# A change to a kernel

A Trainium2 kernel in Tile. Each change is traced through the code before it is run; then its result is given, and at the end why.

## The inputs

From the reference program:

~~~python
D_MODEL = 1024
BATCH = 1
SEQ = 256
DEPTH = 2
N_META = 16
MIX_WIDTH = 512
N_BRANCH = 3
N_Q_HEADS = 8
N_KV_HEADS = 2
HEAD_DIM = 64
Q_GROUP = N_Q_HEADS // N_KV_HEADS
WINDOW = 128
BLOCK = 128
ROPE_THETA = 10000.0
SSM_GROUP_SIZE = 16
SSM_GROUPS = MIX_WIDTH // SSM_GROUP_SIZE
SSM_STATE = 64
DT_MIN = 1e-3
DT_MAX = 1e-1
POOL_WINDOWS = (2, 4, 8, 16)
POOL_GROUP = MIX_WIDTH // len(POOL_WINDOWS)
D_FF = 4 * D_MODEL
EPS = 1e-6
NEG_INF = -1e30
Q_W = N_Q_HEADS * HEAD_DIM
KV_W = N_KV_HEADS * HEAD_DIM
OFF_Q = 0
OFF_K = OFF_Q + Q_W
OFF_V = OFF_K + KV_W
OFF_SSM = OFF_V + KV_W
OFF_POOL = OFF_SSM + MIX_WIDTH
OFF_GATE = OFF_POOL + MIX_WIDTH
D_IN = OFF_GATE + N_BRANCH * D_MODEL
kernel_name = "hybrid_gated_swa_s5_pool_encoder"
~~~

The reference program's inputs, by name, type and shape:

~~~text
x: float32 [1, 256, 1024]
meta_tokens: float32 [16, 1024]
norm_mix: float32 [2, 1024]
w_in: float32 [2, 1024, 4864]
attn_sink: float32 [2, 8]
ssm_lam_re: float32 [2, 2, 32, 64]
ssm_lam_im: float32 [2, 2, 32, 64]
ssm_log_dt: float32 [2, 2, 32]
ssm_b_re: float32 [2, 2, 32, 64, 16]
ssm_b_im: float32 [2, 2, 32, 64, 16]
ssm_c_re: float32 [2, 2, 32, 16, 64]
ssm_c_im: float32 [2, 2, 32, 16, 64]
ssm_d: float32 [2, 512]
ssm_glu_w: float32 [2, 512, 512]
ssm_glu_b: float32 [2, 512]
pool_w: float32 [2, 4, 128, 128]
pool_scale: float32 [2, 512]
w_branch: float32 [2, 3, 512, 1024]
w_out: float32 [2, 1024, 1024]
norm_mlp: float32 [2, 1024]
w_up: float32 [2, 1024, 4096]
w_down: float32 [2, 4096, 1024]
norm_final: float32 [1024]
~~~

## The kernel

This version passes the check below. Parts that the changes do not touch are left out, as marked.

~~~python
import math
from contextlib import ExitStack
import numpy as np
import concourse.bass as bass
import concourse.tile as tile
from concourse import mybir
from concourse._compat import with_exitstack
F32 = mybir.dt.float32
F32R = mybir.dt.float32r
I32 = mybir.dt.int32
AF = mybir.ActivationFunctionType
ALU = mybir.AluOpType
PSUM = bass.MemoryType.PSUM
DRAM = bass.MemoryType.DRAM
P = 128
D = 1024
KT = 8
NT = 272
NM = 16
DEPTH = 2
G = 32
LG = DEPTH * G
T = 4
C = NT // T
HC = C // 2
EPS = 1e-6
MAGIC = 12582912.0
# ... lines 28 to 33 left out
BOOST = 10.0
STEPS = 0
CAP = 1.0
FLAG = 16
LAGT = 1
# ... lines 39 to 42 left out
LAGP = 3
# ... lines 44 to 47 left out
SLAG = 1
ULAG = 3
LAGH = 2
TAIL = 3
AHEAD = 3
SPLIT = 2
WARM = 5
TB = 5
WINDOWS = (2, 4, 8, 16)
TWO_PI = 6.283185
EXP_C = (0.0013814601844534258, 0.008368715218959944, 0.04166838788830009, 0.1666652064534539,
         0.4999999344869878, 1.0)
SIN_C = (-0.00019517298882327887, 0.008332178145231697, -0.16666654943681816)
COS_C = (2.4438451419793905e-05, -0.0013887367514012659, 0.04166664686640138, -0.5)
C_ID, C_ONE, C_J, C_EDGE, C_MASK, C_MMETA = 0, 128, 256, 291, 355, 899
C_W = 1171
B_B, B_C, B_M, B_COS, B_SIN, B_RHO = 0, 1024, 2304, 2560, 2840, 3120
B_W = 3392
def _r(ap):
    return ap.bitcast(F32R)
@with_exitstack
def encoder(ctx: ExitStack, tc: tile.TileContext, a: dict, out: bass.AP):
    nc = tc.nc
    V, S, PO, SY = nc.vector, nc.scalar, nc.gpsimd, nc.sync
    late = []
    class TE:
        @staticmethod
        def matmul(*args, **kw):
            i = nc.tensor.matmul(*args, **kw)
            return tc.keep_in_program_order(i) if late else i
        @staticmethod
        def transpose(*args, **kw):
            i = nc.tensor.transpose(*args, **kw)
            return tc.keep_in_program_order(i) if late else i
    cp = ctx.enter_context(tc.tile_pool(name="cp", bufs=1))
    wp = ctx.enter_context(tc.tile_pool(name="wp", bufs=1))
    sp = ctx.enter_context(tc.tile_pool(name="sp", bufs=1))
    pm = ctx.enter_context(tc.tile_pool(name="pm", bufs=1, space=PSUM))
    dp = ctx.enter_context(tc.tile_pool(name="dp", bufs=1, space=DRAM))
    h = cp.tile([P, KT, NT], F32, name="h")
    xh = cp.tile([P, KT, NT], F32, name="xh")
    xl = cp.tile([P, KT, NT], F32, name="xl")
    consts = cp.tile([P, C_W], F32, name="consts")
    vecs = cp.tile([P, 76], F32, name="vecs")
    ident = consts[:, C_ID : C_ID + P]
    ones = consts[:, C_ONE : C_ONE + P]
    jtab = consts[:, C_J : C_J + HC + 1]
    def gain(n, k):
        return vecs[:, n * KT + k : n * KT + k + 1]
    def glu_b(l, m):
        return vecs[:, 40 + 4 * l + m : 41 + 4 * l + m]
    def pscale(l, m):
        return vecs[:, 48 + 4 * l + m : 49 + 4 * l + m]
    def slots(i, name):
        return cp.tile([P, 8, NT], F32, tag=f"slots{i}", name=name, bufs=1)
    ys = {}
    def ybuf(b, t):
        return ys[b][:, t, :], ys[b][:, 4 + t, :]
    def mm_tile(name):
        return pm.tile([P, 512], F32, tag="mm", name=name, bufs=3)
    def aux_tile(name):
        return pm.tile([P, 512], F32, tag="aux", name=name, bufs=2)
    def tmp(name):
        return sp.tile([P, NT], F32, tag="tmp", name=name, bufs=TB)
# ... lines 112 to 114 left out
    def plan(ap, split=True):
        chunks.append((ap, split))
        return len(chunks) - 1
    WHOLE = {(0, 0), (0, 2)}
    raws = []
    def need(i, pinned=False):
        for j in range(len(raws), min(i + AHEAD + 1, len(chunks))):
            raws.append(wp.tile([P, 8, P], F32, tag="raw", name=f"raw{j}", bufs=3))
            SY.dma_start(raws[j][:, : chunks[j][0].shape[1], :], chunks[j][0])
        for j in range(len(made), min(i + SPLIT + 1, len(chunks))):
            hi, lo = None, raws[j]
            if chunks[j][1]:
                hi = wp.tile([P, 8, P], F32, tag="hi", name=f"hi{j}", bufs=3)
                lo = wp.tile([P, 8, P], F32, tag="lo", name=f"lo{j}", bufs=3)
# ... lines 129 to 137 left out
    def whole(i):
        need(i)
        return made[i]
    def first_need(k):
        need(k - SPLIT, pinned=True)
    def product(ps, ws, xs, start=True, stop=True):
        n = len(ws)
        for i, ((wh, wl), (xa, xb)) in enumerate(zip(ws, xs)):
            TE.matmul(ps, _r(wh), _r(xa), start=start and i == 0, stop=False)
            TE.matmul(ps, _r(wh), _r(xb), start=False, stop=False)
            TE.matmul(ps, _r(wl), _r(xa), start=False, stop=stop and i == n - 1)
    ORDER = ((0, 1, 2, 3), (2, 3, 0, 1))
    plans = {}
    for l in range(DEPTH):
        plans[l, "in"] = [plan(a["w_in"][l, m]) for m in (*ORDER[l], *range(4, 11))]
        plans[l, "pool"] = plan(a["pool_w"][l], split=False)
# ... lines 154 to 184 left out
        def __init__(self, gen, rate, first=False):
            self.gen, self.rate, self.wait, self.credit = gen, rate, 0, 0.0
            side.insert(0 if first else len(side), self)
        def step(self):
            late.append(1)
            try:
                cost, self.wait = next(self.gen)
                self.credit -= cost
            except StopIteration:
                side.remove(self)
            late.pop()
        def run(self, rate):
            self.wait -= 1
            self.credit = min(self.credit + rate, max(rate, CAP))
            while self in side and self.wait <= 0 and self.credit > 0:
                self.step()
        def finish(self):
            while self in side:
                self.step()
    def pump(boost=0.0):
        for e in list(side):
            e.run(boost or e.rate)
    def first_pumps(after):
        with tc.issue_after(after):
            for _ in range(STEPS):
                pump()
    ssq = cp.tile([P, NT], F32, name="ssq")
    def squares(k, t0):
        hk = h[:, k, t0:]
        if k == 0:
            S.activation(ssq[:, t0:], hk, AF.Square)
        else:
            sq = tmp(f"sq{k}")
            S.activation(sq[:, t0:], hk, AF.Square)
            if k == KT - 1:
                return sq
            V.tensor_add(ssq[:, t0:], ssq[:, t0:], sq[:, t0:])
    def feed(n, k, t0):
        hk = h[:, k, t0:]
        S.activation(_r(xh[:, k, t0:]), hk, AF.Copy, scale=gain(n, k))
        V.scalar_tensor_tensor(
            _r(xl[:, k, t0:]), hk, gain(n, k), xh[:, k, t0:], ALU.mult, ALU.subtract
        )
        return squares(k, t0)
    eps = cp.tile([P, 1], F32, name="eps")
    PO.memset(eps, EPS)
    S.activation(ssq[:, 0:1], eps, AF.Abs_reciprocal_sqrt)
    def stats(name, t0, parts=None):
        parts = parts or [ssq]
        ps = aux_tile(f"ss_{name}")[:, t0:NT]
        for i, p_ in enumerate(parts):
            TE.matmul(ps, ones, p_[:, t0:], start=i == 0, stop=i == len(parts) - 1)
        y = sp.tile([P, NT], F32, tag="rstd", name=f"rstd_{name}", bufs=2)
        x, t = tmp(f"nx_{name}")[:, t0:], tmp(f"nt_{name}")[:, t0:]
        yy = y[:, t0:]
        S.activation(yy, ps, AF.Abs_reciprocal_sqrt, scale=1.0 / D, bias=eps)
# ... lines 241 to 247 left out
        return y, ia.ins, iv.ins
    par = {}
    space = []
    def st(n=1):
        k = next(k for k, (_, o) in enumerate(space) if o + n * G <= _.shape[1])
        t_, o = space[k]
        space[k] = (t_, o + n * G)
        t_ = t_[:, o : o + n * G]
        return t_ if n == 1 else t_.rearrange("p (n g) -> p n g", n=n)
# ... lines 257 to 269 left out
        V.tensor_tensor(k, k, k1, ALU.subtract)
        for q in (k1, k):
            V.tensor_scalar(q, q, 127.0, 8388608.0, ALU.add, ALU.mult)
            V.tensor_copy(e.bitcast(I32), q)
            V.tensor_tensor(p, p, e, ALU.mult)
        return p
    def twice(c, s, co, so, w):
        V.scalar_tensor_tensor(so, s, 2.0, c, ALU.mult, ALU.mult)
        V.scalar_tensor_tensor(w, s, -2.0, s, ALU.mult, ALU.mult)
        V.tensor_scalar(co, w, 1.0, None, ALU.add)
    lams = {}
    def params_load(l, eng):
        if l == 0:
            space[:] = [(slots(3, "scratch").rearrange("p s n -> p (s n)"), 0)]
        else:
            space[:] = [
                (sp.tile([P, 1024], F32, tag=f"b{i}", name=f"scratch{i}", bufs=1), 0) for i in (1, 2)
            ]
        lams[l] = st(3)
        eng.dma_start(lams[l], a["lam"][l])
    def ssm_params(l):
        if l not in lams:
            params_load(l, SY)
        lam = lams[l]
        lr, li = lam[:, 0], lam[:, 1]
        m5 = st(5)
        mt = m5[:, 1:]
        if not par:
            par.update(
                f4=cp.tile([P, G], F32, name="f4"),
                f=cp.tile([P, 2, G], F32, name="f"),
                f2=cp.tile([P, 2, 8, 2, 4], F32, name="f2"),
                gt=cp.tile([P, 2, 4, 4, 2, 8], F32, name="gt"),
                bz=cp.tile([P, 2, 8, 48], F32, name="bz"),
                ub=cp.tile([P, 2, 4, 2, C], F32, name="ub"),
                rhos=cp.tile([P, DEPTH, G], F32, name="rhos"),
            )
            PO.memset(par["bz"], 0.0)
            PO.memset(par["ub"], 0.0)
        f4, f, f2, gt = par["f4"], par["f"], par["f2"], par["gt"]
        rho = par["rhos"][:, l]
        dt = exp_acc(lam[:, 2])
        yield 3.0, 0
        x, th = st(), st()
        V.tensor_tensor(x, lr, dt, ALU.mult)
        V.tensor_tensor(th, li, dt, ALU.mult)
        mag = exp_acc(x)
        V.tensor_copy(mt[:, 2], mag)
        V.tensor_tensor(mt[:, 1], mag, mag, ALU.mult)
        V.tensor_tensor(mt[:, 0], mt[:, 1], mag, ALU.mult)
        V.memset(mt[:, 3], 1.0)
        V.tensor_tensor(m5[:, 0], mt[:, 1], mt[:, 1], ALU.mult)
        S.activation(rho, m5[:, 0], AF.Copy)
        yield 3.0, 0
        k, z, s_, c_, w = st(), st(), st(), st(), st()
        V.tensor_scalar(k, th, 1.0 / (2 * math.pi), MAGIC, ALU.mult, ALU.add)
        V.tensor_scalar(k, k, -MAGIC, None, ALU.add)
        c1 = 6.28125
        c2 = float(np.round((2 * math.pi - c1) * 2**22) / 2**22)
        for c in (c1, c2, 2 * math.pi - c1 - c2):
            V.scalar_tensor_tensor(th, k, -c, th, ALU.mult, ALU.add)
        V.tensor_scalar(f4, th, 4.0 / (2 * math.pi), None, ALU.mult)
        V.tensor_scalar(k, f4, MAGIC, -MAGIC, ALU.add, ALU.add)
        V.tensor_tensor(f4, f4, k, ALU.subtract)
        V.tensor_scalar(th, th, 0.25, None, ALU.mult)
        V.tensor_tensor(z, th, th, ALU.mult)
        V.tensor_scalar(s_, z, SIN_C[0], None, ALU.mult)
        for d in SIN_C[1:]:
            V.scalar_tensor_tensor(s_, s_, d, z, ALU.add, ALU.mult)
        V.scalar_tensor_tensor(s_, s_, 1.0, th, ALU.add, ALU.mult)
        V.tensor_scalar(c_, z, COS_C[0], None, ALU.mult)
# ... lines 341 to 343 left out
        yield 3.0, 0
        ct, sn = st(4), st(4)
        s2, c2_ = st(), st()
        twice(c_, s_, c2_, s2, w)
        twice(c2_, s2, ct[:, 0], sn[:, 0], w)
        twice(ct[:, 0], sn[:, 0], ct[:, 1], sn[:, 1], w)
        twice(ct[:, 1], sn[:, 1], ct[:, 3], sn[:, 3], w)
        V.tensor_tensor(ct[:, 2], ct[:, 1], ct[:, 0], ALU.mult)
        V.tensor_tensor(w, sn[:, 1], sn[:, 0], ALU.mult)
        V.tensor_tensor(ct[:, 2], ct[:, 2], w, ALU.subtract)
        V.tensor_tensor(sn[:, 2], sn[:, 1], ct[:, 0], ALU.mult)
        V.tensor_tensor(w, ct[:, 1], sn[:, 0], ALU.mult)
        V.tensor_tensor(sn[:, 2], sn[:, 2], w, ALU.add)
        yield 2.0, 0
        ar, ai, den = st(), st(), st()
        V.tensor_tensor(ar, mag, ct[:, 0], ALU.mult)
        V.tensor_scalar(ar, ar, -1.0, None, ALU.add)
        V.tensor_tensor(ai, mag, sn[:, 0], ALU.mult)
# ... lines 362 to 373 left out
        ffd = dp.tile([P, 2, P], F32, name=f"ffd{l}")
        ff = st(8).rearrange("p (c s) g -> p c s g", c=2)
        us = [st(8).rearrange("p (c s) g -> p c s g", c=2) for _ in range(2)]
        for x, tr, fx in ((us[0], ct, f), (us[1], sn, f[:, ::-1])):
            V.tensor_tensor(
                x, tr.unsqueeze(1).to_broadcast([P, 2, 4, G]), fx.unsqueeze(2).to_broadcast([P, 2, 4, G]), ALU.mult
            )
        for ri in range(2):
# ... lines 382 to 392 left out
        yield 2.0, FLAG
        ps = aux_tile(f"fft{l}")
        fs = temp(f"fs{l}")[:, : 2 * P]
        for ri in range(2):
            TE.transpose(
                ps[:, ri * P : (ri + 1) * P], ff[:, ri].rearrange("p s g -> p (s g)"), ident
            )
        S.activation(fs, ps[:, : 2 * P], AF.Copy)
        S.dma_start(ffd.rearrange("p c n -> p (c n)"), fs)
        par["ffd", l] = ffd
        yield 0.2, 0
        for lo in (0, 64):
            r_ = slice(lo, lo + 64)
            for ri, tr in ((0, ct), (1, sn)):
                o = gt[r_, ri] if lo == 0 else gt[r_, ri, ::-1]
                i0, i1 = (x[r_].rearrange("p e (q g) -> p e q g", q=4) for x in (m5[:, 3::-1], tr))
                V.tensor_tensor(o[:, :, :, 0], i0, i1, ALU.mult)
        for ri, sg in ((0, -1.0), (1, 1.0)):
            S.activation(gt[:, ri, :, :, 1], gt[:, ri, :, :, 0], AF.Copy, scale=sg)
        yield 1.0, 0
    def temp(name):
        return sp.tile([P, 2 * NT], F32, tag="te", name=name, bufs=3)
    prepared = {}
    def prepare(l, q, bun):
        g0 = 8 * q
        nm = f"{l}_{q}"
        f2, bz, gt = par["f2"], par["bz"], par["gt"]
        b1 = sp.tile([P, 1024], F32, tag="b1", name=f"b1{nm}", bufs=1)
        b2 = sp.tile([P, 1024], F32, tag="b2", name=f"b2{nm}", bufs=1)
        cc = sp.tile([P, 384], F32, tag="cc", name=f"cc{nm}", bufs=1)
        bc = sp.tile([P, 256], F32, tag="bc", name=f"bc{nm}", bufs=1)
        fd = par["ffd", l].rearrange("(s q b r) c n -> q b s (r c n)", s=T, q=4, b=2)
        SY.dma_start(cc, a["c_col"][l, q])
        SY.dma_start(bc, a["b_col"][l, q])
        for b in range(2):
            r_ = slice(64 * b, 64 * b + 64)
            SY.dma_start(b1[r_], a["b_row"][l, q, b].unsqueeze(1).to_broadcast([16, T, 1024]))
        for b in range(2):
            r_ = slice(64 * b, 64 * b + 64)
            SY.dma_start(b2[r_], fd[q, b].unsqueeze(0).to_broadcast([16, T, 1024]))
        ang, rr = temp(f"an{nm}")[:, :280], temp(f"rr{nm}")[:, :280]
        av = ang.rearrange("p (g j) -> p g j", g=8)
        f4 = par["f4"][:, g0 : g0 + 8].unsqueeze(2).to_broadcast([P, 8, HC + 1])
        V.tensor_tensor(av, f4, jtab.unsqueeze(1).to_broadcast([P, 8, HC + 1]), ALU.mult)
        V.tensor_scalar(rr, ang, MAGIC, -MAGIC, ALU.add, ALU.add)
        V.tensor_tensor(ang, ang, rr, ALU.subtract)
        S.activation(bun[:, B_SIN : B_SIN + 280], ang, AF.Sin, scale=TWO_PI)
        S.activation(rr, ang, AF.Sin, scale=TWO_PI / 2)
        S.activation(rr, rr, AF.Square)
        S.activation(bun[:, B_COS : B_COS + 280], rr, AF.Copy, scale=-2.0, bias=1.0)
        rho = bun[:, B_RHO : B_RHO + 272].rearrange("p (g j) -> p g j", g=8)
        rh = par["rhos"][:, l, g0 : g0 + 8].unsqueeze(2).to_broadcast([P, 8, HC])
        S.activation(rho, rh, AF.Copy)
        PO.memset(rho[:, :, 0], 0.0)
        yield 1.0, 0
        cv = cc.rearrange("p (x n) -> p x n", n=16)
        cs = bun[:, B_C : B_C + 1280].rearrange("p (c g m) -> p c g m", c=2, g=8)
        cg = bun[:, B_C : B_C + 1280].rearrange("p (x e n) -> p x e n", x=16, e=5)
        S.activation(cg[:, 0:8, 0], cv[:, 0:8], AF.Copy)
        S.activation(cg[:, 8:, 0], cv[:, 8:16], AF.Copy, scale=-1.0)
        ge = [
            gt[:, x, :, q].rearrange("p e c g -> p (c g) e").unsqueeze(3).to_broadcast([P, 16, 4, 16])
            for x in range(2)
        ]
        ce = [cv[:, 8 * x : 8 * x + 16].unsqueeze(2).to_broadcast([P, 16, 4, 16]) for x in range(2)]
        te = bun[:, B_B : B_B + 1024].rearrange("p (x e n) -> p x e n", x=16, e=4)
        o = cg[:, :, 1:]
        V.tensor_tensor(o, ce[0], ge[0], ALU.mult)
        yield 1.2, 0
        V.tensor_tensor(te, ce[1], ge[1], ALU.mult)
        V.tensor_tensor(o, o, te, ALU.subtract)
        yield 2.4, 0
        b1v, b2v = (x.rearrange("p (r c n) -> p r c n", r=4, c=2) for x in (b1, b2))
        bm = bun[:, B_B : B_B + 1024].rearrange("p (r c n) -> p r c n", r=4, c=2)
        bv = bc.rearrange("p (h x n) -> p h x n", h=2, x=8)
        dd = sp.tile([16, 8, 16], F32, tag="dd", name=f"dd{nm}", bufs=1)
        V.tensor_tensor(
            dd, dvec[:, l * G + g0 : l * G + g0 + 8].unsqueeze(2).to_broadcast([16, 8, 16]),
            ident[0:16, 0:16].unsqueeze(1).to_broadcast([16, 8, 16]), ALU.mult,
        )
        td = dp.tile([16, 8, 7, 16], F32, name=f"td{nm}")
        for hb in range(2):
            gs = slice(4 * hb, 4 * hb + 4)
            tq = temp(f"tq{nm}{hb}")
            V.tensor_tensor(
                tq[:, :256].rearrange("p (x y n) -> p x y n", x=2, y=8),
                bv[:, hb].unsqueeze(1).to_broadcast([P, 2, 8, 16]),
                f2[:, :, 2 * q + hb].rearrange("p x c g -> p x (c g)").unsqueeze(3).to_broadcast([P, 2, 8, 16]),
                ALU.mult,
            )
            tv = tq[:, :256].rearrange("p (x c g n) -> p x c g n", x=2, c=2, g=4)
            bt = tq[:, 256:384].rearrange("p (c g n) -> p c g n", c=2, g=4)
            V.tensor_tensor(bt, tv[:, 0], tv[:, 1, ::-1], ALU.add)
            S.activation(bz[0:64, :, gs, 0:16], bt[0:64], AF.Copy)
            S.activation(bz[64:, :, gs, 32:48], bt[64:], AF.Copy)
            c = hb
            te = temp(f"tm{nm}{c}")[:, :512]
            tv = te.rearrange("p (r n) -> p r n", r=4)
            o = bm[:, :, c]
            V.tensor_tensor(o, b1v[:, :, c], b2v[:, :, 0], ALU.mult)
            V.tensor_tensor(tv, b1v[:, :, 1 - c], b2v[:, :, 1], ALU.mult)
            V.tensor_tensor(o, o, tv, ALU.add if c else ALU.subtract)
            yield 2.7, LAGT if hb else 0
        ps = aux_tile(f"tp{nm}")
        for gl in range(4):
            for c in range(2):
                for hb in range(2):
                    g = 4 * hb + gl
                    TE.matmul(
                        ps[64 * hb : 64 * hb + 48, gl * 80 : gl * 80 + 80], bz[:, c, g, :], cs[:, c, g, :],
                        start=c == 0, stop=c == 1,
                    )
        pv = ps[:, :320].rearrange("p (g e n) -> p g e n", g=4, e=5)
        for hb in range(2):
            gs = slice(4 * hb, 4 * hb + 4)
            fw, bw = pv[64 * hb : 64 * hb + 16], pv[64 * hb + 32 : 64 * hb + 48]
            tz = temp(f"td{nm}{hb}")[0:16, :448].rearrange("p (g e n) -> p g e n", g=4, e=7)
            S.activation(tz[:, :, 3:7], fw[:, :, 0:4], AF.Copy)
            S.activation(tz[:, :, 0:3], bw[:, :, 2:5], AF.Copy)
            V.tensor_tensor(dd[:, gs], bw[:, :, 0], dd[:, gs], ALU.add)
            V.tensor_tensor(tz[:, :, 3], tz[:, :, 3], dd[:, gs], ALU.add)
            SY.dma_start(td[:, gs], tz)
        yield 0.5, 0
        mv = bun[:, B_M : B_M + 256].rearrange("(b q s) (r n) -> b s q r n", b=2, s=T, r=4)
        tw = td.rearrange("q (r b) e n -> b q r (e n)", b=2)
        for b in range(2):
            for s in range(T):
                SY.dma_start(mv[b, s], tw[b, :, :, 16 * s : 16 * s + 64])
        prepared[l, q] = True
        yield 0.1, 0
    def bundle(name):
        return sp.tile([P, B_W], F32, tag="bun", name=name, bufs=2)
    bund = dp.tile([2, P, B_W], F32, name="bund")
    dvec = cp.tile([16, LG], F32, name="dvec")
    SY.dma_start(dvec, a["d_vec"])
    PIECES = ((0, B_C), (B_C, B_M), (B_M, B_W))
    buns = {}
    def prep(l):
        yield from ssm_params(l)
        for q in range(4):
            while l == 0 and q >= 2 and q - 2 not in scanned:
                yield 0.0, 1
            bun = bundle(f"b{l}{q}")
            yield from prepare(l, q, bun)
            if l == 0 or q >= 2:
                buns[l, q] = bun
            else:
                for o, e in PIECES:
                    SY.dma_start(bund[q, :, o:e], bun[:, o:e])
    zt = cp.tile([P, 4, NT], F32, name="zt")
    udram = {}
    scanned = set()
    def scan_quarter(l, q):
        nm = f"{l}_{q}"
        while (l, q) not in udram or (l, q) not in prepared:
            yield 0.0, 1
        if (l, q) in buns:
            bun = buns[l, q]
        else:
            bun = bundle(f"b{l}{q}s")
            for o, e in PIECES:
                SY.dma_start(bun[:, o:e], bund[q, :, o:e])
        u = par["ub"][:, q % 2]
        uv = udram[l, q].rearrange("(b r q) (s c) -> b (q s) r c", r=4, b=2, s=T)
        for b in range(2):
            SY.dma_start(u[64 * b : 64 * b + 64, :, b], uv[b])
        yield 0.0, ULAG
        bm = bun[:, B_B : B_B + 1024].rearrange("p (r c n) -> p r c n", r=4, c=2)
        cs = bun[:, B_C : B_C + 1280].rearrange("p (c g m) -> p c g m", c=2, g=8)
        mv = bun[:, B_M : B_M + 256].rearrange("p (r n) -> p r n", r=4)
        cosv = bun[:, B_COS : B_COS + 280].rearrange("p (g j) -> p g j", g=8)
        sinv = bun[:, B_SIN : B_SIN + 280].rearrange("p (g j) -> p g j", g=8)
        rho = bun[:, B_RHO : B_RHO + 272]
        x = sp.tile([P, 1088], F32, tag="sx", name=f"x{nm}", bufs=1)
        z = sp.tile([P, 1096], F32, tag="sz", name=f"z{nm}", bufs=1)
        xv = x.rearrange("p (t g j) -> p t g j", t=4, g=8)
        zv = z.rearrange("p (t m) -> p t m", t=4)
        runs = (slice(0, 4, 3), slice(1, 3))
        def tab(v, gs, t):
            n = len(range(gs.start, gs.stop, gs.step or 1))
            return v[:, gs, :HC].unsqueeze(1).to_broadcast([P, t, n, HC])
        for hb in range(2):
            ps = pm.tile([P, 1024], F32, tag="ll", name=f"l{nm}{hb}", bufs=1)
            for rl in range(2):
                r = 2 * hb + rl
                for c in range(2):
                    for d in range(2):
                        for b in range(2):
                            r_ = slice(64 * b, 64 * b + 64)
                            ub = u[r_, r, b].rearrange("p (s j) -> p s j", s=2)
                            ub = (ub[:, :, ::-1] if d else ub[:, ::-1]) if c else (ub[:, ::-1, ::-1] if d else ub)
                            o = 512 * b + 4 * HC * rl + C * c
                            TE.matmul(
                                ps[64 * d : 64 * d + 64, o : o + C], bm[r_, r, c, 64 * d : 64 * d + 64], ub,
                                start=True, stop=True,
                            )
            gs = slice(4 * hb, 4 * hb + 4)
            o = xv[:, :, gs]
            tv = temp(f"tl{nm}{hb}").rearrange("p (t g j) -> p t g j", t=4, g=4)
            for b in range(2):
                lv = ps[:, 512 * b : 512 * b + 8 * HC].rearrange("p (r t j) -> p t r j", r=2, t=4)
                cb, sb_ = (tab(x, slice(4 * hb + b, 4 * hb + 4, 2), 4) for x in (cosv, sinv))
                V.tensor_tensor(o[:, :, b::2], lv, cb, ALU.mult)
                V.tensor_tensor(tv[:, :, b::2], lv[:, ::-1], sb_, ALU.mult)
            V.tensor_tensor(o[:, 0:2], o[:, 0:2], tv[:, 0:2], ALU.add)
            V.tensor_tensor(o[:, 2:4], o[:, 2:4], tv[:, 2:4], ALU.subtract)
            yield 2.1, (LAGL0, LAGL1)[l] if hb == 0 else 0
        sm = sp.tile([P, 4, 16], F32, tag="sm", name=f"sm{nm}", bufs=1)
        ze, e1, e2, s34 = (sm[:, i].rearrange("p (c g) -> p c g", c=2) for i in range(4))
        n = 8 * HC
        for k in range(2):
# ... lines 604 to 610 left out
            if k == 0:
# ... lines 612 to 614 left out
                V.memset(heads, 0.0)
                c34 = cosv[:, :, HC].unsqueeze(1).to_broadcast([P, 2, 8])
                s34t = sinv[:, :, HC].unsqueeze(1).to_broadcast([P, 2, 8])
                V.tensor_tensor(e1, ze, c34, ALU.mult)
                V.tensor_tensor(e2, ze, s34t, ALU.mult)
                V.tensor_tensor(s34[:, 0], e1[:, 0], e2[:, 1], ALU.subtract)
                V.tensor_tensor(s34[:, 1], e1[:, 1], e2[:, 0], ALU.add)
                g0 = 8 * q
                V.tensor_tensor(
                    e1, s34, par["rhos"][:, l, g0 : g0 + 8].unsqueeze(1).to_broadcast([P, 2, 8]), ALU.mult
                )
                xf = xv[:, runs[1], :, 0]
# ... lines 627 to 633 left out
        st2 = sp.tile([P, 1088], F32, tag="st2", name=f"st2{nm}", bufs=1)
        so = st2.rearrange("p (c g m) -> p c g m", c=2, g=8)
        zc = [
            zv[:, t, 1 : 1 + n].rearrange("p s (g j) -> p s g j", g=8) for t in (slice(0, 2), slice(3, 1, -1))
        ]
        al = slice(0, 8)
        for c in range(2):
            tv = temp(f"tr{nm}{c}").rearrange("p (g s j) -> p s g j", g=8, s=2)
            V.tensor_tensor(sv[:, c], zc[c], tab(cosv, al, 2), ALU.mult)
            V.tensor_tensor(tv, zc[1 - c], tab(sinv, al, 2), ALU.mult)
# ... lines 644 to 646 left out
            yield 1.9, c * (LAGY0, LAGY1)[l]
        ps = aux_tile(f"y{nm}")
        for r in range(4):
            for i in range(3):
                for b in range(2):
                    g = 2 * r + b
                    w_, m_ = (mv[:, r], u[:, r, b]) if i == 0 else (cs[:, i - 1, g, 16:], so[:, i - 1, g])
                    TE.matmul(
                        ps[64 * b : 64 * b + 64, r * C : (r + 1) * C], w_, m_, start=i == 0, stop=i == 2
                    )
        yt = sp.tile([P, NT], F32, tag="yt", name=f"yt{nm}", bufs=1)
        S.activation(yt, ps[:, :NT], AF.Copy)
        yd = dp.tile([P, NT], F32, name=f"yd{nm}")
        SY.dma_start(yd, yt)
        yq = sp.tile([P, T, C], F32, tag="yq", name=f"yq{nm}", bufs=1)
        yv = yd.rearrange("(b t q) (r c) -> b (q r) t c", b=2, t=T, r=4)
        for b in range(2):
            SY.dma_start(yq[64 * b : 64 * b + 64], yv[b])
        S.activation(
            zt[:, q].rearrange("p (c t) -> p c t", t=T), yq.rearrange("p t c -> p c t"), AF.Gelu
# ... lines 667 to 670 left out
    def scans(l):
        scanned.clear()
        for i, q in enumerate(ORDER[l]):
            yield from scan_quarter(l, q)
            if i:
                cold.append(ORDER[l][i - 1])
    def attention(l, kr, qr, vt, waits):
# ... lines 678 to 684 left out
        for gi, (q0, w, mk) in enumerate(groups):
            yps = pm.tile([P, 512], F32, tag="yps", name=f"yps{l}{gi}", bufs=1)
            per = 2 if w == P else 1
            n, hw = 2 * per, per * P
            for tp in range(2 if w == P else 1):
                nm = f"{l}{gi}{tp}"
                sc = sp.tile([P, 4, 4], F32, tag="sc", name=f"sc{nm}", bufs=2)
                mx, nm_, su, es = (sc[:, i, :n].rearrange("p (j t) -> p j t", j=2) for i in range(4))
                if w == P:
                    snk = vecs[:, 56 + 8 * l : 64 + 8 * l].rearrange("p (j t) -> p j t", j=2)
                    snk = snk[:, :, 2 * tp : 2 * tp + 2]
                else:
                    snk = vecs[:, 72 + 2 * l : 74 + 2 * l].rearrange("p (j t) -> p j t", j=2)
                pr = {}
                for t in range(per):
                    pss = [aux_tile(f"s{nm}{j}{t}") for j in range(2)]
                    if w == P:
                        for j in range(2):
                            r_ = slice(64 * j, 64 * j + 64)
                            TE.matmul(
                                pss[j][:, :NT], qr[2 * tp + t][r_, q0 : q0 + P], kr[r_],
                                start=True, stop=True,
                            )
                    else:
                        for tt in range(4):
                            for j in range(2):
                                r_ = slice(64 * j, 64 * j + 64)
                                TE.matmul(
                                    pss[j][32 * tt : 32 * tt + 32, :NT], qr[tt][r_, 0:32], kr[r_],
                                    start=True, stop=True,
                                )
                    for j in range(2):
                        p_ = sp.tile([P, NT], F32, tag="pp", name=f"p{nm}{j}{t}", bufs=4)
                        V.tensor_tensor_reduce(
                            p_, pss[j][:, :NT], mk, 0.125, -3e38, ALU.add, ALU.max, mx[:, j, t : t + 1]
                        )
                        pr[j, t] = p_
# ... lines 722 to 737 left out
                for i in range(4):
                    if prev is not None:
                        k, pts, kn = prev
                        for j in range(2):
                            TE.matmul(
                                yps[64 * j : 64 * j + 64, tp * hw : (tp + 1) * hw],
                                vt[:kn, k, 64 * j : 64 * j + 64], pts[:kn, j * hw : (j + 1) * hw],
                                start=k == 0, stop=k == 2,
                            )
                    if i < 3:
                        k0, kn = tiles[i]
                        pst = aux_tile(f"pt{nm}{i}")
                        for (j, t), p_ in pr.items():
                            o = (j * per + t) * P
                            TE.transpose(pst[:kn, o : o + P], p_[:, k0 : k0 + kn], ident)
                        pts = sp.tile([P, 512], F32, tag="pts", name=f"pts{nm}{i}", bufs=2)
                        S.activation(pts[:kn, : n * P], pst[:kn, : n * P], AF.Copy)
# ... lines 755 to 763 left out
    def pooling(l, i, u, pw, t0):
# ... lines 765 to 767 left out
        while (1 << n_) < w:
            d1, d2 = (1, 0) if n_ == 0 else (1 << (n_ - 1), 1 << (n_ - 1))
            nlo, nhi = lo + d1, hi - d2
            nx = sp.tile([P, NT + 16], F32, tag="pl", name=f"pl{l}{i}{n_}", bufs=2)
# ... lines 772 to 784 left out
        yield 0.6 + 0.35 * n_, LAGP
        ps = aux_tile(f"pps{l}{i}")[:, : NT - t0]
        TE.matmul(ps, pw[i][1], dl[:, t0:], start=True, stop=True)
        hi_, lo_ = ybuf(0, i)
        if (l, 0) in WHOLE:
# ... lines 790 to 796 left out
    with tc.high_priority():
        params_load(0, S)
        for k in range(4):
            SY.dma_start(h[:, 2 * k : 2 * k + 2, :], a["h0"][:, 2 * k : 2 * k + 2, :])
        S.dma_start(consts[:, C_ONE : C_ONE + P], a["consts"][:, C_ONE : C_ONE + P])
        S.dma_start(vecs, a["vecs"])
        warm = slots(1, "warm")
        PO.memset(warm[:, 0], 1.0)
        ps = aux_tile("warm_ps")
# ... lines 806 to 819 left out
    def first(k):
        xn = tmp(f"xn{k}")
        pin(V.tensor_tensor(xn, h[:, k], rstd, ALU.mult))
        S.activation(_r(xh[:, k]), xn, AF.Copy, scale=gain(0, k))
        return xn
    def second(k, xn):
        pin(V.scalar_tensor_tensor(_r(xl[:, k]), xn, gain(0, k), xh[:, k], ALU.mult, ALU.subtract))
# ... lines 827 to 836 left out
    for l in range(DEPTH):
        t0 = 0 if l == 0 else NM
        N = NT - t0
# ... lines 840 to 843 left out
        def scaled(o, ps):
            if rstd is None:
                S.activation(o, ps, AF.Copy)
            else:
                r = rstd[:, NT - ps.shape[1] :] if len(ps.shape) == 2 else rstd.rearrange(
                    "p (c s) -> p s c", s=T)
                V.tensor_tensor(o, ps, r, ALU.mult)
        def proj(i, full=True, name=""):
            ps = mm_tile(f"pj{name}{l}")
            n = NT if full else N
            ws, x_ = need(i), xs if full else xc
            product(ps[:, :n], ws[:4], x_[:4], stop=False)
            pump()
            product(ps[:, :n], ws[4:], x_[4:], start=False)
            return ps[:, :n]
        def evac_u(q, ps):
            ue = tmp(f"ue{l}{q}").rearrange("p (s c) -> p s c", s=T)
            scaled(ue[:, ::-1], ps.rearrange("p (c s) -> p s c", s=T))
            ud = dp.tile([P, NT], F32, name=f"ud{l}{q}")
            S.dma_start(ud, ue.rearrange("p s c -> p (s c)"))
            udram[l, q] = ud
# ... lines 865 to 888 left out
        def rope(ps, o, c0, name):
            n = NT - c0
            xe = tmp(f"xe{name}")[:, :n]
            for p0 in range(0, P, 32):
                S.activation(xe[p0 : p0 + 32], ps[p0 ^ 32 : (p0 ^ 32) + 32], AF.Copy)
            V.tensor_tensor(o[:, c0:], ps, crs[:, c0:], ALU.mult)
            yield 0.4, 1
            V.tensor_tensor(xe, xe, srs[:, c0:], ALU.mult)
            V.tensor_tensor(o[:, c0:], o[:, c0:], xe, ALU.add)
            yield 0.7, 0
        vt = sp.tile([P, 3, P], F32, tag="vt", name=f"vt{l}", bufs=1)
        def values(ps):
            scaled(ve, ps)
            yield 0.1, 1
            vp = aux_tile(f"vp{l}")
            for i, (k0, kn) in enumerate(((0, P), (P, P), (2 * P, NM))):
                TE.transpose(vp[:kn, i * P : (i + 1) * P], ve[:, k0 : k0 + kn], ident)
            S.activation(vt[:, 0:2].rearrange("p i n -> p (i n)"), vp[:, : 2 * P], AF.Copy)
            S.activation(vt[:NM, 2], vp[:NM, 2 * P : 3 * P], AF.Copy)
            yield 0.1, 0
# ... lines 909 to 912 left out
        def urgent(gen):
            e = Side(gen, 5.0, True)
            waits.append(e)
            e.step()
            e.wait += 1
            return e
# ... lines 919 to 929 left out
        for i in range(4):
            ps = proj(plans[l, "in"][10 + i], name=f"p{i}")
            pw = pw or need(plans[l, "pool"])
            u = sp.tile([P, NT + 16], F32, tag="pu", name=f"pu{l}{i}", bufs=2)
# ... lines 934 to 940 left out
        def gate(b, m):
            ps = proj(plans[l, "g", b][m], full=False, name=f"g{b}{m}")
            g = gates[:, m, t0:]
            if rstd is None:
                S.activation(g, ps, AF.Tanh, scale=0.5)
            else:
                V.tensor_tensor(g, ps, rstd[:, t0:], ALU.mult)
                S.activation(g, g, AF.Tanh, scale=0.5)
            pump()
# ... lines 950 to 977 left out
        def split_z(q):
            S.activation(_r(zs[:, q, t0:]), zt[:, q, t0:], AF.Copy)
            V.tensor_sub(_r(zs[:, 4 + q, t0:]), zt[:, q, t0:], zs[:, q, t0:])
# ... lines 981 to 998 left out
        for m2 in range(2):
            gw = need(plans[l, "glu"][m2])
            for i in range(2):
                m = 2 * m2 + i
                ps = mm_tile(f"gl{l}{m}")[:, :N]
                product(ps, [gw[4 * i + q] for q in ORDER[l]], zx)
                tb = tmp(f"gt{l}{m}")[:, t0:]
                hb = sp.tile([P, 1], F32, tag="hb", name=f"hb{l}{m}", bufs=2)
                S.activation(hb, glu_b(l, m), AF.Copy, scale=0.5)
                S.activation(tb, ps, AF.Tanh, scale=0.5, bias=hb)
                V.scalar_tensor_tensor(tb, tb, 1.0, zt[:, m, t0:], ALU.add, ALU.mult)
                hi, lo = ybuf(2, m)
# ... lines 1011 to 1026 left out
        for m in range(8):
# ... lines 1028 to 1030 left out
            sq7 = feed(2 * l + 1, m, t0)
        if l == DEPTH - 1:
            break
        rq = sp.tile([P, NT], F32, tag="rq", name=f"rq{l}", bufs=1)
# ... lines 1035 to 1078 left out
    H = P
# ... lines 1080 to 1082 left out
    gf = slots(4, "gf").rearrange("p s n -> p (s n)")[:, :D]
    SY.dma_start(gf, a["gfin"].to_broadcast([P, D]))
    two = pm.tile([P, 1024], F32, tag="ll", name="acc0", bufs=1)
    accs = [
        [two[:, :512], two[:, 512:]],
        [pm.tile([P, 512], F32, tag="yps", name="acc1", bufs=1), aux_tile("acc2")],
    ]
    def tok(x, b):
        return x[:, NM + H * b : NM + H * b + H]
    def small(name):
        return sp.tile([P, 2], F32, tag="sml", name=name, bufs=12)
    def rsqrt(name, x):
        w = x.shape[1]
        m_, y, t, z = (small(f"{name}{i}")[:, :w] for i in range(4))
        S.activation(y, x, AF.Abs_reciprocal_sqrt, scale=1.0 / D, bias=eps)
        V.tensor_scalar(m_, x, 1.0 / D, EPS, ALU.mult, ALU.add)
        V.tensor_tensor(t, y, y, ALU.mult)
        V.scalar_tensor_tensor(t, t, -0.5, m_, ALU.mult, ALU.mult)
        V.scalar_tensor_tensor(z, t, 1.5, y, ALU.add, ALU.mult)
        return z
    def turned(g):
        b, c = g // 2, g % 2
        ps = mm_tile(f"hT{g}")
        for i in range(4):
            TE.transpose(ps[:, i * P : (i + 1) * P], tok(h[:, 4 * c + i], b), ident)
        S.activation(hT[:, b, 512 * c : 512 * c + 512], ps, AF.Copy)
    stream = iter(plans["mlp"])
    hid = []
    def up(m):
        ps = mm_tile(f"up1{m}")[:, :N]
        product(ps, need(next(stream)), xc)
        re, sq = tmp(f"re1{m}")[:, t0:], tmp(f"rs1{m}")[:, t0:]
        hi, lo = (r[:, m % 8, t0:] for r in ring)
        S.activation(re, ps, AF.Relu)
        S.activation(sq, re, AF.Square)
        S.activation(_r(hi), re, AF.Square)
        V.tensor_tensor(_r(lo), sq, hi, ALU.subtract)
        hid.append(tuple(r[:, m % 8] for r in ring))
    def down(m, ws, b, c):
        (wh, wl), (hi, lo) = ws, hid[m]
        o = accs[b][c]
        for i, (x, w) in enumerate(((hi, wh), (lo, wh), (hi, wl))):
            TE.matmul(
                o, _r(tok(x, b)), _r(w[:, 4 * c : 4 * c + 4].rearrange("p m n -> p (m n)")),
                start=m == 0 and i == 0, stop=m == 31 and i == 2,
            )
    for m in range(LAGH):
        up(m)
    ps = aux_tile("sst")
    for b in range(2):
        for i, p_ in enumerate((ssq, sq7)):
            TE.matmul(ps[:, b : b + 1], tok(p_, b), ones[:, 0:1], start=i == 0, stop=i == 1)
    rm = rsqrt("rm", ps[:, 0:2])
    rq = small("rq")
# ... lines 1137 to 1149 left out
    for b in range(2):
        for c in range(2):
            for e in held[32 - TAIL :]:
                down(*e, b, c)
            cs = slice(512 * c, 512 * c + 512)
            r = res[:, b, cs]
            V.scalar_tensor_tensor(r, accs[b][c], rq[:, b : b + 1], hT[:, b, cs], ALU.mult, ALU.add)
            S.activation(hT[:, b, cs], r, AF.Square, accum_out=st[b][:, c : c + 1])
            if c == 0:
                V.tensor_tensor(hT[:, b, cs], r, gf[:, cs], ALU.mult)
        ss = small(f"ss{b}")
        V.tensor_tensor(ss[:, 0:1], st[b][:, 0:1], st[b][:, 1:2], ALU.add)
# ... lines 1162 to 1164 left out
        V.scalar_tensor_tensor(res[:, b, 512:], res[:, b, 512:], rf, gf[:, 512:], ALU.mult, ALU.mult)
        SY.dma_start(out[H * b : H * b + H, 512:], res[:, b, 512:])
def _tables():
    c = np.zeros((P, C_W), np.float32)
    i = np.arange(P)
    c[:, C_ID : C_ID + P] = np.eye(P)
    c[:, C_ONE : C_ONE + P] = 1.0
    inv = np.float32(10000.0) ** (-np.arange(32, dtype=np.float32) * np.float32(2.0) / np.float32(64.0))
    ang = (np.arange(NT, dtype=np.float32)[None, :] * inv[i % 32][:, None]).astype(np.float32)
    sgn = np.where(i % 64 < 32, -1.0, 1.0)[:, None]
    rope = np.stack([np.cos(ang.astype(np.float64)), sgn * np.sin(ang.astype(np.float64))], axis=1)
    key = np.arange(NT - NM)
    for b in range(2):
# ... lines 1178 to 1182 left out
    for k, w in enumerate(WINDOWS):
        tok = np.concatenate([np.arange(8), np.arange(NT - 8, NT)])
        cnt = np.clip(tok + w // 2, 0, NT) - np.clip(tok - w // 2, 0, NT)
        c[:, C_EDGE + 16 * k : C_EDGE + 16 * k + 16] = (1.0 / cnt.astype(np.float32)).astype(np.float32)
    j = np.arange(HC)
    c[:, C_J : C_J + HC] = j
    c[:, C_J + HC] = HC
    return c, rope.astype(np.float32)
def _pack(w):
    k, m = w.shape
    return w.reshape(k // P, P, m // P, P).transpose(2, 1, 0, 3)
def _layout(i):
    f = {k: np.asarray(v) for k, v in i.items()}
    L = DEPTH
    o = dict(zip(("consts", "rope"), _tables()))
    h0 = np.concatenate([f["meta_tokens"], f["x"][0]], axis=0)
    o["h0"] = h0.T.reshape(KT, P, NT).transpose(1, 0, 2)
    heads = np.concatenate([np.r_[64 * t : 64 * t + 64, 64 * (t + 4) : 64 * (t + 4) + 64] for t in range(4)])
    g = np.arange(512).reshape(4, 4, 2, 16)
    feed = g.transpose(0, 2, 1, 3).reshape(-1)
    chan = g.transpose(0, 2, 3, 1).reshape(-1)
    g0 = 1792
    cols = np.concatenate([
        768 + feed, 512 + np.arange(128), 640 + np.arange(128), heads,
        1280 + np.arange(512), g0 + 2048 + np.arange(1024), g0 + np.arange(1024), g0 + 1024 + np.arange(1024)])
    o["w_in"] = np.stack([_pack(f["w_in"][l][:, cols]) for l in range(L)])
    wb = []
    for l in range(L):
        w = f["w_branch"][l]
        per = []
        for b in (w[2], w[0][heads], w[1][chan]):
            p = _pack(b)
            per.append(p.reshape(4, 2, P, 4, P).transpose(0, 2, 1, 3, 4).reshape(4, P, 8, P))
        wb.append(np.stack(per))
    o["w_br"] = np.stack(wb)
    o["w_out"] = np.stack([_pack(f["w_out"][l]) for l in range(L)])
    o["w_up"] = np.stack([_pack(f["w_up"][l]) for l in range(L)])
    o["w_dn"] = np.stack([
        _pack(f["w_down"][l]).reshape(8, P, 4, 8, P).transpose(0, 2, 1, 3, 4) for l in range(L - 1)])
    o["w_dt"] = f["w_down"][L - 1].reshape(32, P, 8, P)
    o["gfin"] = f["norm_final"].reshape(1, D)
    o["glu_w"] = np.stack([
        _pack(f["ssm_glu_w"][l][chan][:, chan]).reshape(2, 2, P, 4, P).transpose(0, 2, 1, 3, 4).reshape(2, P, 8, P)
        for l in range(L)])
    o["pool_w"] = f["pool_w"].transpose(0, 2, 1, 3)
    v = []
    for n in (f["norm_mix"][0], f["norm_mlp"][0], f["norm_mix"][1], f["norm_mlp"][1], f["norm_final"]):
        v.append(n.reshape(KT, P).T)
    for n in (f["ssm_glu_b"][:, chan], f["pool_scale"]):
        v += [n[l].reshape(4, P).T for l in range(L)]
    v += [np.broadcast_to(f["attn_sink"][l][None], (P, 8)) for l in range(L)]
    v += [np.repeat(f["attn_sink"][l].reshape(2, 4), 32, axis=1).T for l in range(L)]
    o["vecs"] = np.concatenate(v, axis=1)
    ld = np.broadcast_to(f["ssm_log_dt"][..., None], f["ssm_lam_re"].shape)
    lam = np.stack([f["ssm_lam_re"], f["ssm_lam_im"], ld])
    o["lam"] = lam.transpose(1, 2, 4, 0, 3).reshape(L, P, 3, G)
    b = np.stack([f["ssm_b_re"], f["ssm_b_im"]])
    b = b.reshape(2, L, 2, 4, 4, 2, 64, 16)
    o["b_row"] = b.transpose(1, 3, 5, 7, 4, 0, 2, 6).reshape(L, 4, 2, 16, 1024)
    bc = b.reshape(2, L, 2, 4, 2, 4, 64, 16)
    o["b_col"] = bc.transpose(1, 3, 2, 6, 4, 0, 5, 7).reshape(L, 4, P, 256)
    c = np.stack([f["ssm_c_re"], f["ssm_c_im"], f["ssm_c_re"]])
    c = c.reshape(3, L, 2, 4, 8, 16, 64)
    o["c_col"] = c.transpose(1, 3, 2, 6, 0, 4, 5).reshape(L, 4, P, 384)
    o["d_vec"] = f["ssm_d"].reshape(L, G, 16).transpose(2, 0, 1).reshape(16, LG)
    return {k: np.ascontiguousarray(x, dtype=x.dtype) for k, x in o.items()}
def build(arrays):
    import concourse.bacc as _bacc
    nc = _bacc.Bacc("TRN2", target_bir_lowering=False, num_devices=1)
    args = {}
    for name, x in arrays.items():
        args[name] = nc.dram_tensor(
            f"in_{name}_dram", x.shape, mybir.dt.from_np(x.dtype), kind="ExternalInput"
        ).ap()
    out = nc.dram_tensor("out_0_dram", (NT - NM, D), F32, kind="ExternalOutput").ap()
    with tile.TileContext(nc) as tc:
        encoder(tc, args, out)
    return nc
def kernel(**inputs):
    from concourse.bass_utils import run_bass_kernel_spmd as _run
    arrays = _layout(inputs)
    nc = build(arrays)
    r = _run(nc, [{f"in_{k}_dram": x for k, x in arrays.items()}], core_ids=[0])
    got = r.results[0]["out_0_dram"]
    return np.ascontiguousarray(got.reshape(1, NT - NM, D))
~~~

## The check

Each version is built for the chip and then run in the instruction-level simulator with its race detector on. The run must end, and the outputs must be finite and agree with the reference within bounds. A version can fail by a data race, a semaphore race, a deadlock, NaN or inf, wrong values, a read of memory that it has not written, or a refusal by the build. The simulator fills memory that was never written with NaN and refuses most reads of bytes that still belong to an earlier tile. Tile gives a tile its slot at its first write; tiles of one tag take their slots in the order in which the code first writes them, while other ready work may be reordered; a deadlock over slots is found when the kernel is built.

## Change 1, to the kernel above

~~~diff
--- before.py
+++ after.py
@@ -300,7 +300,7 @@
                 f=cp.tile([P, 2, G], F32, name="f"),
                 f2=cp.tile([P, 2, 8, 2, 4], F32, name="f2"),
                 gt=cp.tile([P, 2, 4, 4, 2, 8], F32, name="gt"),
-                bz=cp.tile([P, 2, 8, 48], F32, name="bz"),
+                bz=cp.tile([P, 2, 8, 32], F32, name="bz"),
                 ub=cp.tile([P, 2, 4, 2, C], F32, name="ub"),
                 rhos=cp.tile([P, DEPTH, G], F32, name="rhos"),
             )
@@ -465,12 +465,12 @@
         b1v, b2v = (x.rearrange("p (r c n) -> p r c n", r=4, c=2) for x in (b1, b2))
         bm = bun[:, B_B : B_B + 1024].rearrange("p (r c n) -> p r c n", r=4, c=2)
         bv = bc.rearrange("p (h x n) -> p h x n", h=2, x=8)
-        dd = sp.tile([16, 8, 16], F32, tag="dd", name=f"dd{nm}", bufs=1)
+        dd = sp.tile([P, 2, 16], F32, tag="dd", name=f"dd{nm}", bufs=1)
         V.tensor_tensor(
-            dd, dvec[:, l * G + g0 : l * G + g0 + 8].unsqueeze(2).to_broadcast([16, 8, 16]),
-            ident[0:16, 0:16].unsqueeze(1).to_broadcast([16, 8, 16]), ALU.mult,
+            dd, dvec[:, l, q].unsqueeze(2).to_broadcast([P, 2, 16]),
+            eye.unsqueeze(1).to_broadcast([P, 2, 16]), ALU.mult,
         )
-        td = dp.tile([16, 8, 7, 16], F32, name=f"td{nm}")
+        td = dp.tile([16, 2, 4, 7, 16], F32, name=f"td{nm}")
         for hb in range(2):
             gs = slice(4 * hb, 4 * hb + 4)
             tq = temp(f"tq{nm}{hb}")
@@ -483,8 +483,7 @@
             tv = tq[:, :256].rearrange("p (x c g n) -> p x c g n", x=2, c=2, g=4)
             bt = tq[:, 256:384].rearrange("p (c g n) -> p c g n", c=2, g=4)
             V.tensor_tensor(bt, tv[:, 0], tv[:, 1, ::-1], ALU.add)
-            S.activation(bz[0:64, :, gs, 0:16], bt[0:64], AF.Copy)
-            S.activation(bz[64:, :, gs, 32:48], bt[64:], AF.Copy)
+            S.activation(bz[:, :, gs, 0:16], bt, AF.Copy)
             c = hb
             te = temp(f"tm{nm}{c}")[:, :512]
             tv = te.rearrange("p (r n) -> p r n", r=4)
@@ -493,28 +492,28 @@
             V.tensor_tensor(tv, b1v[:, :, 1 - c], b2v[:, :, 1], ALU.mult)
             V.tensor_tensor(o, o, tv, ALU.add if c else ALU.subtract)
             yield 2.7, LAGT if hb else 0
-        ps = aux_tile(f"tp{nm}")
-        for gl in range(4):
+        pss = [aux_tile(f"tp{nm}{d}") for d in range(2)]
+        for rd in range(2):
             for c in range(2):
-                for hb in range(2):
-                    g = 4 * hb + gl
-                    TE.matmul(
-                        ps[64 * hb : 64 * hb + 48, gl * 80 : gl * 80 + 80], bz[:, c, g, :], cs[:, c, g, :],
-                        start=c == 0, stop=c == 1,
-                    )
-        pv = ps[:, :320].rearrange("p (g e n) -> p g e n", g=4, e=5)
-        for hb in range(2):
-            gs = slice(4 * hb, 4 * hb + 4)
-            fw, bw = pv[64 * hb : 64 * hb + 16], pv[64 * hb + 32 : 64 * hb + 48]
-            tz = temp(f"td{nm}{hb}")[0:16, :448].rearrange("p (g e n) -> p g e n", g=4, e=7)
-            S.activation(tz[:, :, 3:7], fw[:, :, 0:4], AF.Copy)
-            S.activation(tz[:, :, 0:3], bw[:, :, 2:5], AF.Copy)
-            V.tensor_tensor(dd[:, gs], bw[:, :, 0], dd[:, gs], ALU.add)
-            V.tensor_tensor(tz[:, :, 3], tz[:, :, 3], dd[:, gs], ALU.add)
-            SY.dma_start(td[:, gs], tz)
+                for ct in range(4):
+                    g = 4 * rd + ct
+                    for d in range(2):
+                        r_ = slice(64 * d, 64 * d + 64)
+                        TE.matmul(
+                            pss[d][32 * ct : 32 * ct + 32, rd * 80 : rd * 80 + 80], bz[r_, c, g], cs[r_, c, g],
+                            start=c == 0, stop=c == 1,
+                        )
+        fw, bw = (x[:, :160].rearrange("p (r e n) -> p r e n", r=2, e=5) for x in pss)
+        tz = temp(f"td{nm}")[:, :224].rearrange("p (r e n) -> p r e n", r=2, e=7)
+        V.tensor_tensor(dd, bw[:, :, 0], dd, ALU.add)
+        S.activation(tz[:, :, 3:7], fw[:, :, 0:4], AF.Copy)
+        S.activation(tz[:, :, 0:3], bw[:, :, 2:5], AF.Copy)
+        V.tensor_tensor(tz[:, :, 3], tz[:, :, 3], dd, ALU.add)
+        for ct in range(4):
+            SY.dma_start(td[:, :, ct], tz[32 * ct : 32 * ct + 16])
         yield 0.5, 0
         mv = bun[:, B_M : B_M + 256].rearrange("(b q s) (r n) -> b s q r n", b=2, s=T, r=4)
-        tw = td.rearrange("q (r b) e n -> b q r (e n)", b=2)
+        tw = td.rearrange("q x (y b) e n -> b q (x y) (e n)", b=2)
         for b in range(2):
             for s in range(T):
                 SY.dma_start(mv[b, s], tw[b, :, :, 16 * s : 16 * s + 64])
@@ -523,8 +522,10 @@
     def bundle(name):
         return sp.tile([P, B_W], F32, tag="bun", name=name, bufs=2)
     bund = dp.tile([2, P, B_W], F32, name="bund")
-    dvec = cp.tile([16, LG], F32, name="dvec")
+    dvec = cp.tile([P, DEPTH, 4, 2], F32, name="dvec")
+    eye = cp.tile([P, 16], F32, name="eye")
     SY.dma_start(dvec, a["d_vec"])
+    SY.dma_start(eye, a["eye"])
     PIECES = ((0, B_C), (B_C, B_M), (B_M, B_W))
     buns = {}
     def prep(l):
@@ -1244,7 +1245,9 @@
     c = np.stack([f["ssm_c_re"], f["ssm_c_im"], f["ssm_c_re"]])
     c = c.reshape(3, L, 2, 4, 8, 16, 64)
     o["c_col"] = c.transpose(1, 3, 2, 6, 0, 4, 5).reshape(L, 4, P, 384)
-    o["d_vec"] = f["ssm_d"].reshape(L, G, 16).transpose(2, 0, 1).reshape(16, LG)
+    d = f["ssm_d"].reshape(L, 4, 2, 4, 16).transpose(3, 4, 0, 1, 2)
+    o["d_vec"] = np.concatenate([d, np.zeros_like(d)], axis=1).reshape(P, L, 4, 2)
+    o["eye"] = np.tile(np.eye(32, 16, dtype=np.float32), (4, 1))
     return {k: np.ascontiguousarray(x, dtype=x.dtype) for k, x in o.items()}
 def build(arrays):
     import concourse.bacc as _bacc
~~~

### Trace

1. Hunks in order, without judgement.
   - `bz` in `cp` shrinks from [P,2,8,48] to [P,2,8,32].
   - `dd` (tag "dd", bufs=1) becomes [P,2,16], built from `dvec[:, l, q]` and a new `eye`. `td` (DRAM) becomes [16,2,4,7,16].
   - The two `S.activation` writes into `bz` become one, columns 0:16, on all partitions.
   - One aux PSUM tile becomes two, `pss[0]` and `pss[1]`. Eight K=128, M=48 products in two passes become 32 matmuls with K=64, M=32. Evacuation uses one "te" tile instead of two, and four DMAs instead of two.
   - `tw` gets a five-dimensional view.
   - `dvec` becomes [P,DEPTH,4,2], and `eye` [P,16] is added with a DMA.
   - `_layout` rebuilds `d_vec` and adds `eye`.

2. `bz` contents. `PO.memset(par["bz"], 0.0)` covers all 32 columns. `S.activation(bz[:, :, gs, 0:16], bt, AF.Copy)` writes [128,2,4,16] from `bt`, whose view (c g n) has the same shape. hb=0 fills g 0..3 and hb=1 fills g 4..7. Columns 16:32 stay zero in every quarter, since no printed line writes them. Both the old and the new code need the two partition halves separately. Previously the zero blocks separated them, giving output rows 0:16 from partitions 0:64 and rows 32:48 from partitions 64:128. Now the slice `r_` does.

3. The matmul operands. First trip: rd=0, c=0, ct=0, d=0 gives g=0, lhsT `bz[0:64,0,0]` = [64,32], rhs `cs[0:64,0,0]` = [64,80], output `pss[0][0:32, 0:80]`. Middle: rd=0, c=1, ct=3, d=1 gives g=3, K on partitions 64:128, output `pss[1][96:128, 0:80]`. Last: rd=1, c=1, ct=3, d=1 gives g=7, output `pss[1][96:128, 80:160]`. Row starts are 0 or 64 and column starts 0/32/64/96. The Trainium skill's TensorE page ties the tile position to the start partitions and names 0/32/64/96, so all are legal. Width 80 fits one bank.

4. Does concurrency of row tiles hit one bank? The PSUM page states that two TensorE writes from different row tiles into one bank × quadrant collide. Row tile 0 (d=0) writes only `pss[0]` and row tile 64 (d=1) only `pss[1]`. `aux_tile` gives [P,512] fp32, exactly 2 KiB, so the two live tiles occupy different banks. Within one d, the four ct values share a row tile and take different quadrants. No pair meets.

5. Accumulation bits. In quadrant ct of bank d the order is: rd=0 c=0 with start, rd=0 c=1 without, rd=1 c=0 with start, rd=1 c=1 without. A start clears the bits of the bank × written quadrant only, so the starts of ct=1..3 leave quadrant 0 alone. The rd=1 start comes after the rd=0 group has closed, and clears bits, not data. Columns 0:80 therefore keep their sum. Every partial sum is added to once, as before.

6. Are all read PSUM bytes written? `fw` and `bw` read columns 0:160 over 128 partitions. The four ct blocks of 32 rows cover 128 partitions and the two rd blocks cover 160 columns. Rows 16:32 of each block are products with the zero columns of `bz`, so they are 0 when `cs` is finite. `cs` is filled on all partitions by `cg[:, 0:8, 0]`, `cg[:, 8:, 0]` and `o = cg[:, :, 1:]`, 1280 columns in all. No unwritten byte enters.

7. Can two aux tiles with bufs=2 deadlock? First writes come in code order, `pss[0]` then `pss[1]`. Between the first matmul and the last reader there is no `yield`, so no other generator's aux tile falls inside. Readers are Scalar copies and a Vector add; none needs a third aux tile. Printed aux users (fft, `values`, y) also write and evacuate without an intervening yield. `attention` takes `pss = [aux_tile(...) for j in range(2)]` at once, so a pair is already demanded of the tag. Parts of `attention`, `pooling` and `branch` are left out; nothing is assumed of them. `acc2` is held long, but is created after the layer loop, when the layer-1 scans have consumed the layer-1 preparations. On the printed lines the pair closes without a cycle.

8. Evacuation. `tz` is 224 of 544 columns, viewed [P,2,7,16]. `tz[:, :, 3:7]` comes from `fw` e=0..3 and `tz[:, :, 0:3]` from `bw` e=2..4; together all seven e are written. `V.tensor_tensor(dd, bw[:, :, 0], dd, ALU.add)` has one PSUM input and shapes [P,2,16] throughout. The last add has two SBUF inputs, both starting at partition 0. The Vector and Scalar reads of `bw` share a bank; Tile serialises a same-bank pair of two engines within a tensor.

9. The diagonal. Does row 32ct+i hold the right D value? `reshape(L,4,2,4,16)` indexes (l,q,rd,ct,ch), since the group is 8q+4rd+ct. `transpose(3,4,0,1,2)` gives (ct,ch,l,q,rd). Concatenation on axis 1 makes (4,32,L,4,2), which reshapes to [128,2,4,2]. So `dvec[32ct+ch, l, q, rd]` = D of group 8q+4rd+ct, and rows 16..31 of each block are 0. `np.eye(32,16)` tiled four times puts 1 at row 32ct+n, column n. The product equals the old `dvec` × `ident`. It matches the PSUM layout of step 3.

10. DRAM route. `td[:, :, ct]` is [16,2,7,16] and its source `tz[32*ct : 32*ct + 16]` is [16,2,7,16]. Position x=rd, ct is flat group 4rd+ct, the same address as old g. `tw` splits ct = 2y+b, so r = 2x+y and g = 2r+b = 4x+2y+b, the old relation. Can (x y) be one dimension? Strides are 448 for x and 224 for y with two y values: 2·224 = 448, so they merge. `tw[b, :, :, 16*s:16*s+64]` at s=3 spans 48..111 of 112, within bounds. The four ct writes cover all 8 groups before the reads, which Tile orders through `td`.

11. New names and space. `eye` and `dvec` are tiles assigned before `prep` can run, and both are loaded by SY DMAs with matching shapes; `build` creates an input for every key of the dictionary. `float32` is kept. `bz` drops 1024 bytes per partition, `dd` 384, and `dvec` plus `eye` together are smaller than before. No growth. The "te" tag has one tile fewer per quarter, while three slots still serve `tq` and `tm` pairs.

12. Weighing. No fault follows from a printed line. The riskiest new access is the pair of aux tiles written by two row tiles; it closes by `pss[d]` giving each row tile its own bank, and by evacuation before `yield 0.5, 0`. The layout change closes through g=4·rd+ct in `td`, `tw` and `d_vec` alike. What remains is slot pressure with generators partly left out. The forecast is that the version passes.

Verdict before the run: it passes the check (chance of passing: 89 in 100).

### Result

The version passed the check. It also gave the right result on a Trainium2 chip.

## Why change 1 passed

A near version read memory that it had not written, or went out of bounds:

~~~text
RuntimeError: Attempt to read data for psum tensor tp0_00_910 (id: 25) accessed memory that's potentially conflicting with
  - pps00_874 (line 109, id: 23)
~~~

From that version to this one (the hunks that bear on the fault; 3 others are left out):

~~~diff
--- before.py
+++ after.py
@@ -301,8 +301,9 @@
                 f2=cp.tile([P, 2, 8, 2, 4], F32, name="f2"),
                 gt=cp.tile([P, 2, 4, 4, 2, 8], F32, name="gt"),
-                bz=cp.tile([P, 2, 8, 16], F32, name="bz"),
+                bz=cp.tile([P, 2, 8, 32], F32, name="bz"),
                 ub=cp.tile([P, 2, 4, 2, C], F32, name="ub"),
                 rhos=cp.tile([P, DEPTH, G], F32, name="rhos"),
             )
+            PO.memset(par["bz"], 0.0)
             PO.memset(par["ub"], 0.0)
         f4, f, f2, gt = par["f4"], par["f"], par["f2"], par["gt"]
@@ -483,5 +484,5 @@
             bt = tq[:, 256:384].rearrange("p (c g n) -> p c g n", c=2, g=4)
             V.tensor_tensor(bt, tv[:, 0], tv[:, 1, ::-1], ALU.add)
-            S.activation(bz[:, :, gs], bt, AF.Copy)
+            S.activation(bz[:, :, gs, 0:16], bt, AF.Copy)
             c = hb
             te = temp(f"tm{nm}{c}")[:, :512]
@@ -500,5 +501,5 @@
                         r_ = slice(64 * d, 64 * d + 64)
                         TE.matmul(
-                            pss[d][32 * ct : 32 * ct + 16, rd * 80 : rd * 80 + 80], bz[r_, c, g], cs[r_, c, g],
+                            pss[d][32 * ct : 32 * ct + 32, rd * 80 : rd * 80 + 80], bz[r_, c, g], cs[r_, c, g],
                             start=c == 0, stop=c == 1,
                         )
~~~

The place most easily broken is the evacuation. The `fw` and `bw` views of `pss` span all 128 partitions, while each group has only 16 useful rows per 32-partition column block. Here `bz` is 32 columns wide, cleared by `PO.memset(par["bz"], 0.0)` and filled only in `0:16`. Each matmul therefore writes `32 * ct : 32 * ct + 32`; four `ct` blocks and two `rd` passes cover every row and all 160 columns of the views.

The near version wrote `32 * ct : 32 * ct + 16`, leaving rows 16..31 of each quadrant unwritten. Its read of `tp0_00` was refused for bytes still belonging to `pps00`, the earlier tile of tag "aux", as the message names. The deciding rule, that such bytes may not be read, comes from the message and the stated check.

In the passing version only rows `32 * ct : 32 * ct + 16` of `tz` go to `td`, so the padding rows never reach the result. The near version's route through `td` is not printed; if it drops them too, harm on a chip is unlikely (not run). The separate bank per row tile satisfies the Trainium skill's PSUM collision rule, and the chip run gave the right result.

The trace in hindsight. The forecast was right. Step 6 decided it: four blocks of 32 rows make 128 partitions, two blocks of 80 make 160 columns, and the padding rows are products with the zero columns that step 2 established. Step 4 closed the other real risk, since `pss[0]` and `pss[1]` are in different banks. No step that the verdict rests on proved false. Two details were off: step 1 calls the view `tw` five-dimensional, but its result `b q (x y) (e n)` has four dimensions; and step 6 says that `fw` and `bw` read columns 0:160, but that is the span of the views, since `fw` is read only at e=0..3 and `bw` only at e=0 and e=2..4. The recounts agree: strides 448 and 224, 1024 and 384 bytes saved, 48..111 within 112. Step 7 rested partly on left-out lines of `attention`, `pooling` and `branch`; the pass settles its doubt about slot pressure from two "aux" tiles. The final weighing named the bank pair as riskiest rather than the coverage of the padding rows.

To carry over. When matmul outputs are packed into 32-partition column blocks and evacuated by one 128-partition read, check that M fills each block, as here with zero weight columns for the padding, or that the unwritten rows are not read.
